# A change to a kernel

A Trainium2 kernel in Tile. Each change is traced through the code before it is run; then its result is given, and at the end why.

## The reference

~~~python
import jax, jax.numpy as jnp
from jax import lax
import numpy as np
D_MODEL = 2048
BATCH = 1
SEQ = 512
DEPTH = 1
CTX_LEN = 256
GRID_W = 64
N_HEADS = 8
N_KV_HEADS = 2
HEAD_DIM = 128
GROUP = N_HEADS // N_KV_HEADS
ATTN_WIDTH = N_HEADS * HEAD_DIM
KV_WIDTH = N_KV_HEADS * HEAD_DIM
CONV_WIDTH = D_MODEL - ATTN_WIDTH
CONV_GROUPS = 16
CONV_K = 3
IN_WIDTH = ATTN_WIDTH + 2 * KV_WIDTH + 3 * CONV_WIDTH
D_FF = 5632
ROPE_THETA = 10000.0
ROPE_AXIS_DIM = HEAD_DIM // 2
Q_BLOCK = 128
EPS = 1e-6
N_MOD = 6
kernel_name = "hybrid_gqa_shortconv_convffn_dit"
def rmsnorm(x, w):
    xf = x.astype(jnp.float32)
    y = xf * lax.rsqrt(jnp.mean(xf * xf, axis=-1, keepdims=True) + EPS)
    return (y * w.astype(jnp.float32)).astype(x.dtype)
def modulate(h, shift, scale):
    return h * (1.0 + scale[:, None, :]) + shift[:, None, :]
def dwconv3(x, w):
    xp = jnp.pad(x, ((0, 0), (1, 1), (0, 0)))
    return xp[:, :-2] * w[0] + xp[:, 1:-1] * w[1] + xp[:, 2:] * w[2]
def rope_axis(x, pos):
    half = ROPE_AXIS_DIM // 2
    freqs = ROPE_THETA ** (-jnp.arange(half, dtype=jnp.float32) / half)
    ang = pos.astype(jnp.float32)[:, None] * freqs[None, :]
    cos = jnp.cos(ang)[None, :, None, :]
    sin = jnp.sin(ang)[None, :, None, :]
    xf = x.astype(jnp.float32)
    x1, x2 = xf[..., :half], xf[..., half:]
    return jnp.concatenate([x1 * cos - x2 * sin, x2 * cos + x1 * sin], axis=-1)
def rope_2d(x, row, col):
    out = jnp.concatenate([rope_axis(x[..., :ROPE_AXIS_DIM], row),
                           rope_axis(x[..., ROPE_AXIS_DIM:], col)], axis=-1)
    return out.astype(x.dtype)
def split_proj(p):
    o = 0
    q = p[..., o:o + ATTN_WIDTH]; o += ATTN_WIDTH
    k = p[..., o:o + KV_WIDTH]; o += KV_WIDTH
    v = p[..., o:o + KV_WIDTH]; o += KV_WIDTH
    cb = p[..., o:o + CONV_WIDTH]; o += CONV_WIDTH
    cc = p[..., o:o + CONV_WIDTH]; o += CONV_WIDTH
    ch = p[..., o:o + CONV_WIDTH]
    return q, k, v, cb, cc, ch
def heads(t, n_heads):
    b, n = t.shape[:2]
    return t.reshape(b, n, n_heads, HEAD_DIM)
def attend(qb, k, v):
    b, nq = qb.shape[:2]
    qg = qb.reshape(b, nq, N_KV_HEADS, GROUP, HEAD_DIM)
    s = jnp.einsum('bqkgd,bskd->bkgqs', qg, k,
                   preferred_element_type=jnp.float32) * (HEAD_DIM ** -0.5)
    p = jax.nn.softmax(s, axis=-1).astype(v.dtype)
    o = jnp.einsum('bkgqs,bskd->bqkgd', p, v)
    return o.reshape(b, nq, ATTN_WIDTH)
def short_conv(cb, cc, ch, w):
    return cb * dwconv3(cc * ch, w)
def merge_groups(attn, conv, aon, con, w_o):
    return jnp.concatenate([rmsnorm(attn, aon), rmsnorm(conv, con)], axis=-1) @ w_o
def conv_ffn(h, w_up, w_conv, w_down):
    u = dwconv3(h @ w_up, w_conv)
    a, g = u[..., :D_FF], u[..., D_FF:]
    return (jax.nn.silu(g) * a) @ w_down
def setup_inputs(seed: int = 0) -> dict:
    key = jax.random.key(seed)
    ks = jax.random.split(key, 20)
    f32 = jnp.float32
    nrm = lambda k, s, sc: jax.random.normal(k, s, f32) * sc
    return {
        "x": nrm(ks[0], (BATCH, SEQ, D_MODEL), 1.0),
        "c": nrm(ks[1], (BATCH, D_MODEL), 1.0),
        "ctx": nrm(ks[2], (BATCH, CTX_LEN, D_MODEL), 1.0),
        "c_ctx": nrm(ks[3], (D_MODEL,), 1.0),
        "w_ada": nrm(ks[4], (DEPTH, D_MODEL, N_MOD * D_MODEL), 0.5 * D_MODEL ** -0.5),
        "b_ada": nrm(ks[5], (DEPTH, N_MOD * D_MODEL), 0.01),
        "norm1_w": 1.0 + nrm(ks[6], (DEPTH, D_MODEL), 0.02),
        "w_in": nrm(ks[7], (DEPTH, D_MODEL, IN_WIDTH), D_MODEL ** -0.5),
        "q_norm_w": 1.0 + nrm(ks[8], (DEPTH, HEAD_DIM), 0.02),
        "k_norm_w": 1.0 + nrm(ks[9], (DEPTH, HEAD_DIM), 0.02),
        "conv_w": nrm(ks[10], (DEPTH, CONV_K, CONV_WIDTH), CONV_K ** -0.5),
        "attn_out_norm_w": 1.0 + nrm(ks[11], (DEPTH, ATTN_WIDTH), 0.02),
        "conv_out_norm_w": 1.0 + nrm(ks[12], (DEPTH, CONV_WIDTH), 0.02),
        "w_o": nrm(ks[13], (DEPTH, D_MODEL, D_MODEL), D_MODEL ** -0.5),
        "norm2_w": 1.0 + nrm(ks[14], (DEPTH, D_MODEL), 0.02),
        "w_ffn_up": nrm(ks[15], (DEPTH, D_MODEL, 2 * D_FF), D_MODEL ** -0.5),
        "ffn_conv_w": nrm(ks[16], (DEPTH, CONV_K, 2 * D_FF), CONV_K ** -0.5),
        "w_ffn_down": nrm(ks[17], (DEPTH, D_FF, D_MODEL), D_FF ** -0.5),
        "final_norm_w": 1.0 + nrm(ks[18], (D_MODEL,), 0.02),
    }
def reference(x, c, ctx, c_ctx, w_ada, b_ada, norm1_w, w_in, q_norm_w, k_norm_w,
              conv_w, attn_out_norm_w, conv_out_norm_w, w_o, norm2_w,
              w_ffn_up, ffn_conv_w, w_ffn_down, final_norm_w):
    b, n, _ = x.shape
    rows = n // GRID_W
    row = jnp.repeat(jnp.arange(rows, dtype=jnp.int32), GRID_W)
    col = jnp.tile(jnp.arange(GRID_W, dtype=jnp.int32), rows)
    nb = n // Q_BLOCK
    xs, cs = x, ctx
    for i in range(DEPTH):
        last = i == DEPTH - 1
        mod = jax.nn.silu(c) @ w_ada[i] + b_ada[i]
        mod_c = jax.nn.silu(c_ctx)[None, :] @ w_ada[i] + b_ada[i]
        sh1, sc1, g1, sh2, sc2, g2 = jnp.split(mod, N_MOD, axis=-1)
        csh1, csc1, cg1, csh2, csc2, cg2 = jnp.split(mod_c, N_MOD, axis=-1)
        h = modulate(rmsnorm(xs, norm1_w[i]), sh1, sc1)
        hc = modulate(rmsnorm(cs, norm1_w[i]), csh1, csc1)
        q, k, v, cb, cc, ch = split_proj(h @ w_in[i])
        qc, kc, vc, cbc, ccc, chc = split_proj(hc @ w_in[i])
        q = rope_2d(rmsnorm(heads(q, N_HEADS), q_norm_w[i]), row, col)
        k = rope_2d(rmsnorm(heads(k, N_KV_HEADS), k_norm_w[i]), row, col)
        v = heads(v, N_KV_HEADS)
        kc = rmsnorm(heads(kc, N_KV_HEADS), k_norm_w[i])
        vc = heads(vc, N_KV_HEADS)
        k_all = jnp.concatenate([kc, k], axis=1)
        v_all = jnp.concatenate([vc, v], axis=1)
        q_blocks = q.reshape(b, nb, Q_BLOCK, N_HEADS, HEAD_DIM).swapaxes(0, 1)
        attn = lax.map(lambda qb: attend(qb, k_all, v_all), q_blocks)
        attn = attn.swapaxes(0, 1).reshape(b, n, ATTN_WIDTH)
        conv = short_conv(cb, cc, ch, conv_w[i])
        xs = xs + g1[:, None, :] * merge_groups(attn, conv, attn_out_norm_w[i],
                                                  conv_out_norm_w[i], w_o[i])
        if not last:
            qc = rmsnorm(heads(qc, N_HEADS), q_norm_w[i])
            attn_c = attend(qc, kc, vc)
            conv_c = short_conv(cbc, ccc, chc, conv_w[i])
            cs = cs + cg1[:, None, :] * merge_groups(attn_c, conv_c, attn_out_norm_w[i],
                                                       conv_out_norm_w[i], w_o[i])
        h2 = modulate(rmsnorm(xs, norm2_w[i]), sh2, sc2)
        xs = xs + g2[:, None, :] * conv_ffn(h2, w_ffn_up[i], ffn_conv_w[i], w_ffn_down[i])
        if not last:
            hc2 = modulate(rmsnorm(cs, norm2_w[i]), csh2, csc2)
            cs = cs + cg2[:, None, :] * conv_ffn(hc2, w_ffn_up[i], ffn_conv_w[i], w_ffn_down[i])
    return rmsnorm(xs, final_norm_w)
_drawn_inputs = setup_inputs
def setup_inputs(seed=0):
    import zlib
    import numpy as np
    out = dict(_drawn_inputs(seed))
    spreads = {}
    factors = {'b_ada': 3.565,
     'norm1_w': 7.475,
     'q_norm_w': 8.0,
     'k_norm_w': 8.0,
     'attn_out_norm_w': 8.0,
     'conv_out_norm_w': 8.0,
     'norm2_w': 8.0,
     'final_norm_w': 2.844}
    for name, (base, spread) in spreads.items():
        noise = np.random.default_rng([zlib.crc32(name.encode()), seed]).standard_normal(out[name].shape)
        drawn = base * np.exp(spread * noise) if base else spread * noise
        out[name] = __import__('jax').numpy.asarray(drawn.astype(out[name].dtype))
    for name, factor in factors.items():
        out[name] = (out[name] * factor).astype(out[name].dtype)
    return out
~~~

## The kernel

This version passes the check below. Parts that the changes do not touch are left out, as marked.

~~~python
import math
from contextlib import ExitStack
import numpy as np
import concourse.bass as bass
import concourse.tile as tile
from concourse import mybir
from concourse._compat import with_exitstack
F32 = mybir.dt.float32
F32R = mybir.dt.float32r
AF = mybir.ActivationFunctionType
ALU = mybir.AluOpType
MUL, ADD, SUB, POW = ALU.mult, ALU.add, ALU.subtract, ALU.pow
P = 128
D = 2048
KT = D // P
T = 512
NT = T // P
C = 256
S = T + C
H = 8
HKV = 2
# ... lines 22 to 24 left out
CH = 4
EPS = 1e-6
THETA = 10000.0
COLS = [
    ("b_ada", 96), ("norm1_w", 16), ("norm2_w", 16), ("final_norm_w", 16),
    ("q_norm_w", 1), ("k_norm_w", 1), ("attn_out_norm_w", 8), ("conv_out_norm_w", 8),
# ... lines 31 to 38 left out
def r(ap):
    return ap.bitcast(F32R)
@with_exitstack
def tile_hybrid_block(ctx: ExitStack, tc: tile.TileContext, a: dict, out: bass.AP):
    nc = tc.nc
    pe, act, dve, pool, sp = nc.tensor, nc.scalar, nc.vector, nc.gpsimd, nc.sync
    PS = bass.MemoryType.PSUM
    cp = ctx.enter_context(tc.tile_pool(name="cp", bufs=1))
    sm = ctx.enter_context(tc.tile_pool(name="sm", bufs=4))
    wp = ctx.enter_context(tc.tile_pool(name="wp", bufs=3))
    hx = ctx.enter_context(tc.tile_pool(name="hx", bufs=40))
    tp = ctx.enter_context(tc.tile_pool(name="tp", bufs=7))
    dp = ctx.enter_context(tc.tile_pool(name="dp", bufs=1, space=bass.MemoryType.DRAM))
    def big(name):
        return hx.tile([P, T], F32, tag="hx", name=name)
    def tmp(name, n=T):
        return tp.tile([P, T], F32, tag="t", name=name)[:, :n]
    cols = cp.tile([P, NCOL], F32, name="cols")
    sp.dma_start(out=cols, in_=a["cols"])
    ident = cp.tile([P, P], F32, name="ident")
    sp.dma_start(out=ident, in_=a["ident"])
    def col(name, i):
        o = COFF[name] + i
        return cols[:, o:o + 1]
    ones = cp.tile([P, P], F32, name="ones")
    dve.memset(ones, 1.0)
    half = cp.tile([P, 8], F32, name="half")
    dve.memset(half, -0.5)
    sel = cp.tile([P, H, H], F32, name="sel")
    dve.memset(sel, 0.0)
    for h in range(H):
        dve.memset(sel[:, h, h:h + 1], 1.0)
    mod = cp.tile([P, 96], F32, name="mod")
    modc = cp.tile([P, 32], F32, name="modc")
    sil = cp.tile([P, D], F32, name="sil")
    rstd_c = cp.tile([P, T], F32, name="rstd_c")
    accs = cp.tile([P, T], F32, name="accs")
    kraw = [cp.tile([P, T], F32, name=f"kraw{i}") for i in range(HKV)]
    cacc, rcx = kraw[0][:, :C], kraw[0][:, C:]
    acca, rstd_a = kraw
    xp = dp.tile([P, KT, T], F32, name="xp")
    yd = dp.tile([P, 8, T], F32, name="yd")
    warm = sm.tile([P, 8], F32, tag="warm", name="warm", bufs=1)
    pool.tensor_tensor(out=warm, in0=ones[:, :8], in1=half, op=POW)
    def split_w(wr, n, eng=None):
        wh = wp.tile([P, 1024], F32, tag="wh", name="wh")
        wl = wp.tile([P, 1024], F32, tag="wl", name="wl")
        act.copy(r(wh[:, :n]), wr[:, :n])
        (eng or dve).tensor_tensor(out=r(wl[:, :n]), in0=wr[:, :n], in1=wh[:, :n], op=SUB)
        return wh, wl
    behind = [None]
    def fetch_w(dst, src):
        behind[0] = sp.dma_start(out=dst, in_=src).ins.name
    def fetch(dst, src):
        i = sp.dma_start(out=dst, in_=src).ins
        if behind[0] is not None:
            tc.add_manual_dep(i, behind[0], mybir.DependencyInfo(
                mybir.DependencyClass.NoSync, mybir.DependencyReason.DATA), reason="pace")
    def load_w(src, n, eng=None):
        wr = wp.tile([P, 1024], F32, tag="wr", name="wr", bufs=4)
        fetch_w(wr[:, :n], src)
        return split_w(wr, n, eng)
    def mm3(ps, wh, wl, xh, xl, start, stop):
        pe.matmul(ps, r(wh), r(xh), start=start, stop=False)
        pe.matmul(ps, r(wh), r(xl), start=False, stop=False)
        pe.matmul(ps, r(wl), r(xh), start=False, stop=stop)
    def matvec(src, s, dst, tile_, eng=None, add=None):
        acc = sm.tile([P, 2], F32, tag="acc", name="acc")
        for i in range(2):
            wr = tile_()
            fetch(wr, src[:, 1024 * i:1024 * (i + 1)])
            si = s[:, i * 1024:(i + 1) * 1024]
            if eng is None:
                dve.tensor_tensor_reduce(out=wr, in0=wr, in1=si, op0=MUL, op1=ADD,
                                         scale=1.0, scalar=0.0, accum_out=acc[:, i:i + 1])
            else:
                eng.tensor_tensor(out=wr, in0=wr, in1=si, op=MUL)
                act.activation(wr, wr, AF.Identity, accum_out=acc[:, i:i + 1])
        if add is None:
            dve.tensor_tensor(out=dst, in0=acc[:, 0:1], in1=acc[:, 1:2], op=ADD)
        else:
            dve.scalar_tensor_tensor(out=dst, in0=acc[:, 0:1], scalar=acc[:, 1:2], in1=add,
                                     op0=ADD, op1=ADD)
    def ada(j, s, dst, tile_, eng=None):
        matvec(a["w_ada"][j], s, dst, tile_, eng, col("b_ada", j))
    def scale1(dst, w):
        dve.tensor_scalar(out=dst, in0=dst, scalar1=1.0, scalar2=w, op0=ADD, op1=MUL)
    def rstd_cols(src, n, width):
        v = sm.tile([P, 16], F32, tag="rv", name="rv")[:, :n]
        dve.tensor_scalar(out=v, in0=src, scalar1=1.0 / width, scalar2=EPS, op0=MUL, op1=ADD)
        q = sm.tile([P, 16], F32, tag="rq", name="rq")[:, :n]
        for i in range(0, n, 8):
            e = min(i + 8, n)
            pool.tensor_tensor(out=q[:, i:e], in0=v[:, i:e], in1=half[:, :e - i], op=POW)
        return q
    def spread(q, nt, psb):
        dg = tmp("dg", nt * P)
        for t in range(nt):
            dve.tensor_scalar(out=dg[:, t * P:(t + 1) * P], in0=ident, scalar1=q[:, t:t + 1],
                              scalar2=None, op0=MUL)
        pe.matmul(psb, ones, dg, start=True, stop=True)
    def rstd_bcast(acc, nt, width, psum, dst):
        ps = psum("st")
        for t in range(nt):
            pe.matmul(ps[:, 2 * t:2 * t + 2], acc[:, t * P:(t + 1) * P], ones[:, :2],
                      start=True, stop=True)
        q = rstd_cols(ps[:, 0:2 * nt:2], nt, width)
        spread(q, nt, ps[:, :nt * P])
        act.copy(dst, ps[:, :nt * P])
    def shift_split(t, bias, hi, lo):
        act.activation(r(hi), t, AF.Identity, bias=bias)
        dve.scalar_tensor_tensor(out=r(lo), in0=t, scalar=bias, in1=hi, op0=ADD, op1=SUB)
    def conv3(dst, src, w, w0, w1, w2):
        act.activation(dst, src, AF.Identity, scale=w1)
        n = w
        dve.scalar_tensor_tensor(out=dst[:, 1:n], in0=src[:, :n - 1], scalar=w0,
                                 in1=dst[:, 1:n], op0=MUL, op1=ADD)
        dve.scalar_tensor_tensor(out=dst[:, :n - 1], in0=src[:, 1:n], scalar=w2,
                                 in1=dst[:, :n - 1], op0=MUL, op1=ADD)
    def add_square(acc, src, first, n=T, eng=None):
        if first:
            act.activation(acc, src, AF.Square)
        else:
            s = tmp("sq", n)
            act.activation(s, src, AF.Square)
            (eng or pool).tensor_tensor(out=acc, in0=acc, in1=s, op=ADD)
    arx = ctx.enter_context(ExitStack())
    arp = arx.enter_context(tc.tile_pool(name="arp", bufs=3, side="right"))
    def ar_tile():
        return arp.tile([P, 1024], F32, tag="ar", name="ar")
    def wr_tile():
        return wp.tile([P, 1024], F32, tag="wr", name="wr", bufs=4)
    psx = ctx.enter_context(ExitStack())
    psA = psx.enter_context(tc.tile_pool(name="psA", bufs=8, space=PS, reuse_waits="tile"))
    def psum(name):
        return psA.tile([P, T], F32, tag="ps", name=name)
    def load_silu(dst, src):
        rows = [wr_tile() for _ in range(2)]
        for i in range(2):
            sp.dma_start(out=rows[i][0:1, :],
                         in_=src[i * 1024:(i + 1) * 1024].rearrange("(o k) -> o k", o=1))
        for j in range(4):
            ps = psum("cb")
            pe.matmul(ps, ones[0:1, :], rows[j // 2][0:1, (j % 2) * T:(j % 2 + 1) * T],
                      start=True, stop=True)
            act.activation(dst[:, j * T:(j + 1) * T], ps, AF.Silu)
    hh = [big(f"hh{k}") for k in range(KT)]
    hl = [big(f"hl{k}") for k in range(KT)]
    qraw = [None] * H
    NQ = 7
    with tc.tile_pool(name="xpl", bufs=16) as xpl:
        load_silu(sil, a["c"])
        xt = []
        acc, rx = kraw[1], rstd_c
        def sh1(k):
            ada(k, sil, mod[:, k:k + 1], ar_tile)
        g0 = [psum(f"g0_{i}") for i in range(NQ)]
        for k in range(KT):
            x = xpl.tile([P, T], F32, tag="x", name="x")
            fetch(x, a["x"][:, k])
            xt.append(x)
            sc = mod[:, 16 + k:17 + k]
            ada(16 + k, sil, sc, ar_tile)
            scale1(sc, col("norm1_w", k))
            act.activation(r(hh[k]), x, AF.Identity, scale=sc)
            dve.scalar_tensor_tensor(out=r(hl[k]), in0=x, scalar=sc, in1=hh[k], op0=MUL, op1=SUB)
            wh, wl = load_w(a["w_g0"][k], NQ * P, pool)
            add_square(acc, x, k == 0, eng=dve)
            for i in range(NQ):
                sl = slice(i * P, (i + 1) * P)
                mm3(g0[i], wh[:, sl], wl[:, sl], hh[k], hl[k], k == 0, k == KT - 1)
        sh1(0)
        rstd_bcast(acc, NT, D, psum, rx)
        for i in range(NQ):
            qraw[i] = big(f"q{i}")
            dve.tensor_tensor(out=qraw[i], in0=g0[i], in1=rx, op=MUL)
        g0 = [psum(f"g1_{i}") for i in range(7)]
        for k in range(KT):
            if k + 1 < KT:
                sh1(k + 1)
            t = tmp("hm")
            dve.scalar_tensor_tensor(out=t, in0=xt[k], scalar=mod[:, 16 + k:17 + k], in1=rx,
                                     op0=MUL, op1=MUL)
            shift_split(t, mod[:, k:k + 1], hh[k], hl[k])
            wh, wl = load_w(a["w_g1"][k], 7 * P, pool)
            for i in range(7):
                sl = slice(i * P, (i + 1) * P)
                mm3(g0[i], wh[:, sl], wl[:, sl], hh[k], hl[k], k == 0, k == KT - 1)
    ab = ctx.enter_context(ExitStack())
    kvp = ab.enter_context(tc.tile_pool(name="kvp", bufs=1, reuse_waits="tile"))
    cs = kvp.tile([P, T], F32, name="cs")
    sn = kvp.tile([P, T], F32, name="sn")
    Kh = [kvp.tile([P, S], F32, name=f"Kh{i}") for i in range(HKV)]
    Kl = [kvp.tile([P, S], F32, name=f"Kl{i}") for i in range(HKV)]
    Vh = kvp.tile([P, S // P, HKV * P], F32, name="Vh")
    Vl = kvp.tile([P, S // P, HKV * P], F32, name="Vl")
    qs = kvp.tile([P, NT, H], F32, name="qs")
# ... lines 236 to 247 stand in the diff
                if fillers:
                    fillers.pop(0)()
        def ctx_stat(k):
            x = tmp("cx", C)
# ... lines 252 to 267 stand in the diff
            c = tmp("cc")
            act.copy(c, pc)
            dve.tensor_tensor(out=c, in0=c, in1=ph, op=MUL)
            u = tmp("cu")
# ... lines 272 to 280 stand in the diff
                    k = hf * 8 + kk
                    sl = slice(kk * P, (kk + 1) * P)
                    mm3(ps, wh[:, sl], wl[:, sl], hh[k], hl[k], k == 0, k == KT - 1)
            return ps
        def tables(w):
            sp.dma_start(out=cs, in_=a["cos"])
            sp.dma_start(out=sn, in_=a["sin"])
            act.activation(cs, cs, AF.Identity, scale=w)
            act.activation(sn, sn, AF.Identity, scale=w)
        def rope(src, dst, eng):
            t2 = tmp("r2")
            for qd in range(4):
                i0, o0 = qd * 32, (qd ^ 1) * 32
                eng.tensor_tensor(out=t2[o0:o0 + 32, :], in0=src[i0:i0 + 32, :],
                                  in1=sn[i0:i0 + 32, :], op=MUL)
            eng.tensor_tensor(out=dst, in0=src, in1=cs, op=MUL)
            eng.tensor_tensor(out=dst, in0=dst, in1=t2, op=ADD)
        def head_rows(sqs, n):
            ps = psum("hr")
            nh = len(sqs)
            for i, s in enumerate(sqs):
                pe.matmul(ps[:nh, :n], sel[:, i, :nh], s, start=i == 0, stop=i == nh - 1)
            rows = tmp("rows", n)
            act.copy(rows[:nh], ps[:nh, :n])
            pt = psum("ht")
            for t in range(n // P):
                pe.transpose(pt[:, t * nh:(t + 1) * nh], rows[:nh, t * P:(t + 1) * P],
                             ident[:nh, :nh])
            return pt
        kst = []
        def k_evac(i, ps):
            act.copy(kraw[i], ps)
            s = tmp("ksq")
            act.activation(s, ps, AF.Square)
            kst.append(s)
        def q_finish(h):
            if h >= H:
                return
            q = tmp("qf")
            if h < NQ:
                act.activation(q, qraw[h], AF.Identity, bias=qb[:, h:h + 1])
            else:
                act.copy(q, qraw[h])
            s = tmp("qsq")
            act.activation(s, q, AF.Square)
            rope(q, qraw[h], pool)
            pe.matmul(hr[:H, :], sel[:, h, :], s, start=h == 0, stop=h == H - 1)
        def k_finish():
            tables(col("k_norm_w", 0))
            pt = head_rows(kst, T)
            q = rstd_cols(pt[:, :8], 8, P)
            for i in range(HKV):
                t = tmp("kr")
                rope(kraw[i], t, pool)
                psb = psum("kb")
                spread(q[:, i:8:2], NT, psb)
                dve.tensor_tensor(out=t, in0=t, in1=psb, op=MUL)
                act.copy(r(Kh[i][:, :T]), t)
                dve.tensor_tensor(out=r(Kl[i][:, :T]), in0=t, in1=Kh[i][:, :T], op=SUB)
# ... lines 340 to 390 stand in the diff
                k = k2 * 2 + kk
                x = tmp("cx", C)
                sp.dma_start(out=x, in_=a["ctx"][:, k])
                dve.scalar_tensor_tensor(out=x, in0=x, scalar=modc[:, 16 + k:17 + k], in1=rcx,
                                         op0=MUL, op1=MUL)
                hc = tmp("hc")
                hi, lo = hc[:, :C], hc[:, C:]
# ... lines 398 to 418 stand in the diff
            for i in range(HKV):
                psb = psum("kb")
                spread(q[:, i:4:2], C // P, psb[:, :C])
# ... lines 422 to 459 stand in the diff
        def split_q(h):
            qh, ql = tmp("qh"), tmp("ql")
            act.copy(r(qh), qraw[h])
            pool.tensor_tensor(out=r(ql), in0=qraw[h], in1=qh, op=SUB)
            qhl[h] = (qh, ql)
        def scores(u):
            h, pr = units[u]
            kv = h // (H // HKV)
            qh, ql = qhl[h]
            probs[u] = []
            for tt in range(2):
                t = pr * 2 + tt
                ts = slice(t * P, (t + 1) * P)
                sc = psS.tile([P, 2 * T], F32, tag="sc", name="sc")
                for o, n in ((0, T), (T, C)):
                    sl = slice(o, o + n)
                    pe.matmul(sc[:, sl], r(qh[:, ts]), r(Kh[kv][:, sl]), start=True, stop=False)
                    pe.matmul(sc[:, sl], r(qh[:, ts]), r(Kl[kv][:, sl]), start=False, stop=False)
                    pe.matmul(sc[:, sl], r(ql[:, ts]), r(Kh[kv][:, sl]), start=False, stop=True)
                st = sm.tile([P, 4], F32, tag="st4", name="st4", bufs=8)
                dve.reduce_max(out=st[:, 0:1], in_=sc[:, :S], axis=mybir.AxisListType.X)
                dve.tensor_tensor(out=st[:, 1:2], in0=st[:, 0:1], in1=qsn[:, t, h:h + 1], op=MUL)
                p_ = pp.tile([P, S], F32, tag="p", name="p")
                act.activation(p_, sc[:, :S], AF.Exp, bias=st[:, 1:2], scale=qs[:, t, h:h + 1],
                               accum_out=st[:, 2:3])
                dve.reciprocal(st[:, 3:4], st[:, 2:3])
                if tt:
                    act.activation(p_, p_, AF.Identity, scale=st[:, 3:4])
                else:
                    dve.tensor_scalar(out=p_, in0=p_, scalar1=st[:, 3:4], scalar2=None, op0=MUL)
                probs[u].append(p_)
        def values(u):
            h, pr = units[u]
            kv = h // (H // HKV)
            Pn = probs.pop(u)
            if pr == 0:
                ah.append(big("ah"))
                al.append(big("al"))
            hi, lo = ah[h], al[h]
            po = psum("po")[:, :256]
            for k2 in range(S // P // 2):
                pt = psum("pt", 2)
                for kk in range(2):
                    for tt in range(2):
                        k = k2 * 2 + kk
                        pe.transpose(pt[:, kk * 256 + tt * P:kk * 256 + (tt + 1) * P],
                                     Pn[tt][:, k * P:(k + 1) * P], ident)
                ph, pl = big("ph"), big("pl")
                act.copy(r(ph), pt)
                dve.tensor_tensor(out=r(pl), in0=pt, in1=ph, op=SUB)
                for kk in range(2):
                    k = k2 * 2 + kk
                    vs = slice(kv * P, (kv + 1) * P)
                    mm3(po, Vh[:, k, vs], Vl[:, k, vs], ph[:, kk * 256:(kk + 1) * 256],
                        pl[:, kk * 256:(kk + 1) * 256], k == 0, k == S // P - 1)
            ts = slice(pr * 256, (pr + 1) * 256)
            add_square(acca[:, ts], po, h == 0, 256)
            act.activation(r(hi[:, ts]), po, AF.Identity, scale=col("attn_out_norm_w", h))
            dve.scalar_tensor_tensor(out=r(lo[:, ts]), in0=po, scalar=col("attn_out_norm_w", h),
# ... lines 519 to 528 stand in the diff
        early = list(range(38, 48))
        def ada2(n, eng=None):
            for _ in range(n):
                if later:
                    j = later.pop(0)
                    ada(j, sil, mod[:, j:j + 1], ar_tile, eng)
                    if j >= 64:
                        scale1(mod[:, j:j + 1], col("norm2_w", j - 64))
        for m in range(KT):
            if early:
                j = early.pop(0)
                ada(j, sil, mod[:, j:j + 1], ar_tile, pool if j % 2 else None)
            ps = psum("oc")
            wh, wl = load_w(a["w_o"][m, :, 1024:], 1024, pool)
            for k in range(8):
                sl = slice(k * P, (k + 1) * P)
                mm3(ps, wh[:, sl], wl[:, sl], ch_[k], cl_[k], k == 0, k == 7)
            xr = (cs, sn)[m % 2]
            sp.dma_start(out=xr, in_=a["x"][:, m])
            dve.scalar_tensor_tensor(out=ps, in0=ps, scalar=mod[:, 32 + m:33 + m], in1=rstd_c,
                                     op0=MUL, op1=MUL)
            dve.tensor_tensor(out=xr, in0=ps, in1=xr, op=ADD)
            sp.dma_start(out=xp[:, m], in_=xr)
            ada2(1)
    ab.close()
    psD = ctx.enter_context(tc.tile_pool(name="psD", bufs=8, space=PS, reuse_waits="tile"))
    def psum(name):
        return psD.tile([P, T], F32, tag="ps", name=name)
    xsp = ctx.enter_context(tc.tile_pool(name="xsp", bufs=16, reuse_waits="tile"))
    xs = []
    rstd_bcast(acca, NT, 1024, psum, rstd_a)
    for m in range(KT):
        ps = psum("oa")
        wh, wl = load_w(a["w_o"][m, :, :1024], 1024, pool)
        for k in range(8):
            sl = slice(k * P, (k + 1) * P)
            mm3(ps, wh[:, sl], wl[:, sl], ah[k], al[k], k == 0, k == 7)
        x = xsp.tile([P, T], F32, tag="xs", name="xs")
        sp.dma_start(out=x, in_=xp[:, m])
        dve.scalar_tensor_tensor(out=ps, in0=ps, scalar=mod[:, 32 + m:33 + m], in1=rstd_a,
                                 op0=MUL, op1=MUL)
        dve.tensor_tensor(out=x, in0=ps, in1=x, op=ADD)
        add_square(accs, x, m == 0, eng=dve if m > 12 else pool)
        xs.append(x)
        ada2(1)
    rx2 = rstd_c
    rstd_bcast(accs, NT, D, psum, rx2)
    arx.close()
    fp = ctx.enter_context(tc.tile_pool(name="fp", bufs=8, reuse_waits="tile"))
    def gate(i, pa, pg):
        ua, ug = tmp("ua"), tmp("ug")
        conv3(ua, pa, T, col("ffn_conv_w", i), col("ffn_conv_w", 88 + i),
              col("ffn_conv_w", 176 + i))
        conv3(ug, pg, T, col("ffn_conv_w", 44 + i), col("ffn_conv_w", 132 + i),
              col("ffn_conv_w", 220 + i))
        act.activation(ug, ug, AF.Silu)
        pool.tensor_tensor(out=ua, in0=ua, in1=ug, op=MUL)
        if (i // CH) % 2:
            hi, lo = big("fh"), big("fl")
        else:
            hi = fp.tile([P, T], F32, tag="hid", name="fh")
            lo = fp.tile([P, T], F32, tag="hid", name="fl")
        act.copy(r(hi), ua)
        pool.tensor_tensor(out=r(lo), in0=ua, in1=hi, op=SUB)
        return hi, lo
    hh, hl, hid = [], [], []
    g0 = [psum(f"u0_{i}") for i in range(6)]
    for k in range(KT):
        t = tmp("hm")
        dve.scalar_tensor_tensor(out=t, in0=xs[k], scalar=mod[:, 64 + k:65 + k], in1=rx2,
                                 op0=MUL, op1=MUL)
        hi, lo = big("hh"), big("hl")
        shift_split(t, mod[:, 48 + k:49 + k], hi, lo)
        hh.append(hi)
        hl.append(lo)
        wh, wl = load_w(a["w_u0"][k], 6 * P)
        for i in range(6):
            sl = slice(i * P, (i + 1) * P)
            mm3(g0[i], wh[:, sl], wl[:, sl], hi, lo, k == 0, k == KT - 1)
    for i in range(3):
        hid.append(gate(i, g0[i], g0[3 + i]))
    def up(m):
        ps = psum("up")
        for hf in range(2):
            wh, wl = load_w(a["w_up"][m, :, hf * 1024:(hf + 1) * 1024], 1024)
            for kk in range(8):
                k = hf * 8 + kk
                sl = slice(kk * P, (kk + 1) * P)
                mm3(ps, wh[:, sl], wl[:, sl], hh[k], hl[k], k == 0, k == KT - 1)
        return ps
    def down(c, ts=slice(0, T), last=False):
        n = ts.stop - ts.start
        for m2 in range(KT // 2):
            wh, wl = load_w(a["w_dn"][c, :, m2 * 1024:(m2 + 1) * 1024], 1024)
            for mm in range(2):
                m = m2 * 2 + mm
                ps = psum("dn")[:, :n]
                for kk in range(CH):
                    sl = slice((mm * CH + kk) * P, (mm * CH + kk + 1) * P)
                    hi, lo = hid[c * CH + kk]
# ... lines 629 to 646 left out
    for hf in range(2):
        ts = slice(hf * 256, (hf + 1) * 256)
# ... lines 649 to 720 left out
~~~

## The check

Each version is built for the chip and then run in the instruction-level simulator with its race detector on. The run must end, and the outputs must be finite and agree with the reference within bounds. A version can fail by a data race, a semaphore race, a deadlock, NaN or inf, wrong values, a read of memory that it has not written, or a refusal by the build. The simulator fills memory that was never written with NaN and refuses most reads of bytes that still belong to an earlier tile. Tile gives a tile its slot at its first write; tiles of one tag take their slots in the order in which the code first writes them, while other ready work may be reordered; a deadlock over slots is found when the kernel is built. The race detector takes semaphore waits and drains, with what follows from them, as order. Queue order serves between TensorE's matmuls and transposes, except in the row-tile case below; on another engine it does not order a compute instruction's write after an earlier compute instruction's read, whatever the distance. It also counts as data races, when nothing orders them, two engines on one PSUM bank and 32-partition quadrant, reads included; two matmuls from different row tiles of one tiling mode into one bank and quadrant; and two Pool instructions in which different Q7 cores both read or both write the same 16 partitions, the cores being counted from each operand's start partition. A wait on an engine's compute instruction covers its earlier compute instructions. Most reads of SBUF or PSUM bytes last written under another tensor's name are refused, padding included.

## Change 1, to the kernel above

~~~diff
--- before.py
+++ after.py
@@ -236,12 +236,21 @@
     qsn = kvp.tile([P, NT, H], F32, name="qsn")
     qb = kvp.tile([P, H], F32, name="qb")
     with tc.tile_pool(name="scp", bufs=1, reuse_waits="tile") as scp:
-        shb = scp.tile([P, D], F32, tag="row", name="shb")
-        for j in range(4):
-            ps = psum("shb")
-            spread(mod[:, 4 * j:4 * j + 4], 4, ps)
-            act.copy(shb[:, j * T:(j + 1) * T], ps)
         silc = scp.tile([P, D], F32, tag="row", name="silc")
+        qacc = scp.tile([P, 2, H], F32, tag="qacc", name="qacc")
+        shb = {}
+        def shift_row(i):
+            shb[i] = scp.tile([P, 2 * T], F32, tag="shb", name="shb")
+            for j in range(2):
+                ps = psum("shb")
+                o = 8 * i + 4 * j
+                spread(mod[:, o:o + 4], 4, ps)
+                act.copy(shb[i][:, j * T:(j + 1) * T], ps)
+        def shift_dot(i, h):
+            wr = ar_tile()
+            fetch(wr, a["w_qt"][h, :, 1024 * i:1024 * (i + 1)])
+            dve.tensor_tensor_reduce(out=wr, in0=wr, in1=shb[i], op0=MUL, op1=ADD, scale=1.0,
+                                     scalar=0.0, accum_out=qacc[:, i, h:h + 1])
         fillers = []
         def fill(n):
             for _ in range(n):
@@ -252,16 +261,23 @@
             sp.dma_start(out=x, in_=a["ctx"][:, k])
             add_square(cacc, x, k == 0, C)
         def ada_c(j):
-            ada(j, silc, modc[:, j:j + 1], ar_tile, pool if j % 2 else None)
+            ada(j, silc, modc[:, j:j + 1], ar_tile, pool if j % 3 == 2 else None)
             if j >= 16:
                 scale1(modc[:, j:j + 1], col("norm1_w", j - 16))
-        for i in range(NQ):
-            fillers.append(lambda i=i: matvec(a["w_qt"][i], shb, qb[:, i:i + 1], ar_tile))
-        fillers.append(lambda: load_silu(silc, a["c_ctx"]))
+        load_silu(silc, a["c_ctx"])
+        shift_row(0)
+        dots = [lambda i=i, h=h: shift_dot(i, h) for i in range(2) for h in range(NQ)]
+        dots.insert(NQ, lambda: shift_row(1))
+        dots.append(lambda: dve.tensor_tensor(out=qb[:, :NQ], in0=qacc[:, 0, :NQ],
+                                                in1=qacc[:, 1, :NQ], op=ADD))
+        cq = []
         for j in range(32):
-            fillers.append(lambda j=j: ada_c(j))
+            cq.append(lambda j=j: ada_c(j))
             if j % 2:
-                fillers.append(lambda j=j: ctx_stat(j // 2))
+                cq.append(lambda j=j: ctx_stat(j // 2))
+        while dots:
+            fillers += [dots.pop(0), cq.pop(0)]
+        fillers += cq
         for j in range(32, 38):
             fillers.append(lambda j=j: ada(j, sil, mod[:, j:j + 1], ar_tile, pool if j % 2 else None))
         def conv_group(g, pb, pc, ph):
@@ -272,9 +288,11 @@
             conv3(u, c, T, col("conv_w", g), col("conv_w", 8 + g), col("conv_w", 16 + g))
             dve.tensor_tensor(out=u, in0=u, in1=pb, op=MUL)
             add_square(accs, u, g == 0)
-            sp.dma_start(out=yd[:, g], in_=u)
-        def project(m):
-            ps = psum("pj")
+            if g < 7:
+                sp.dma_start(out=yd[:, g], in_=u)
+            return u
+        def project(m, ps=None):
+            ps = psum("pj") if ps is None else ps
             for hf in range(2):
                 wh, wl = load_w(a["w_in"][m, :, hf * 1024:(hf + 1) * 1024], 1024)
                 for kk in range(8):
@@ -340,51 +358,57 @@
         k_evac(0, g0[6])
         ps = project(9)
         conv_group(0, g0[0], g0[1], g0[2])
-        fill(3)
+        fill(4)
         k_evac(1, ps)
         ps = project(7)
         conv_group(1, g0[3], g0[4], g0[5])
-        fill(3)
+        fill(4)
         qraw[7] = big("q7")
         act.copy(qraw[7], ps)
         k_finish()
-        for g in range(2, 8):
-            pc = project(20 + g)
-            if g == 3:
-                tables(col("q_norm_w", 0))
-                hr = psum("qr")
-            if g >= 3:
-                q_finish(2 * g - 6)
-            fill(3)
-            ph = project(28 + g)
-            if 3 <= g < 7:
-                q_finish(2 * g - 5)
-            fill(3)
-            pb = project(12 + g)
-            fill(3)
-            conv_group(g, pb, pc, ph)
-        pv = [psum(f"v{t}") for t in range(NT)]
-        for ch in range(4):
+        todo = list(range(H))
+        def triplet(g, n):
+            ps = []
+            for i, m in enumerate((20, 28, 12)):
+                ps.append(project(m + g))
+                if 4 <= g < 7 and todo:
+                    q_finish(todo.pop(0))
+                fill(n)
+            conv_group(g, ps[2], ps[0], ps[1])
+        triplet(2, 4)
+        triplet(3, 4)
+        tables(col("q_norm_w", 0))
+        hr = psum("qr")
+        for g in range(4, 7):
+            triplet(g, 4)
+        while len(fillers) > 6:
+            fill(1)
+        rstd_bcast(cacc, C // P, D, psum, rcx)
+        pv = [psum(f"v{t}") for t in range(NT // 2)]
+        pck, pcv = psum("ck"), psum("cv")
+        zero = tmp("zero")
+        dve.memset(zero, 0.0)
+        for ps in pv + [pck, pcv]:
+            pe.matmul(ps, r(zero[:, :P]), r(zero), start=True, stop=False, skip_group_check=True)
+        def half_bank(ps, i):
+            return ps[:, i * 256:(i + 1) * 256]
+        def mm3_half(ps, i, wh, wl, xh, xl, k):
+            o = half_bank(ps, i)
+            last = k == KT - 1 and i == 1
+            pe.matmul(o, r(wh), r(xh), start=False, stop=False, skip_group_check=True)
+            pe.matmul(o, r(wh), r(xl), start=False, stop=False, skip_group_check=True)
+            pe.matmul(o, r(wl), r(xh), start=False, stop=last, skip_group_check=True)
+        def v_chunk(ch):
             wh, wl = load_w(a["w_v"][:, ch * 1024:(ch + 1) * 1024], 1024)
             for kk in range(4):
                 k = ch * 4 + kk
                 sl = slice(kk * 256, (kk + 1) * 256)
                 for t in range(NT):
                     ts = slice(t * P, (t + 1) * P)
-                    o = pv[t][:, :256]
-                    pe.matmul(o, r(hh[k][:, ts]), r(wh[:, sl]), start=k == 0, stop=False)
-                    pe.matmul(o, r(hh[k][:, ts]), r(wl[:, sl]), start=False, stop=False)
-                    pe.matmul(o, r(hl[k][:, ts]), r(wh[:, sl]), start=False, stop=k == KT - 1)
+                    mm3_half(pv[t // 2], t % 2, hh[k][:, ts], hl[k][:, ts], wh[:, sl], wl[:, sl], k)
         def v_evac(t, ps):
-            act.copy(r(Vh[:, t, :]), ps[:, :256])
-            dve.tensor_tensor(out=r(Vl[:, t, :]), in0=ps[:, :256], in1=Vh[:, t, :], op=SUB)
-        for t in range(NT):
-            v_evac(t, pv[t])
-        fill(100)
-        rstd_bcast(cacc, C // P, D, psum, rcx)
-        rstd_bcast(accs, NT, 1024, psum, rstd_c)
-        pck = [psum(f"ck{i}") for i in range(HKV)]
-        pcv = [psum(f"cv{i}") for i in range(C // P)]
+            act.copy(r(Vh[:, t, :]), ps)
+            dve.tensor_tensor(out=r(Vl[:, t, :]), in0=ps, in1=Vh[:, t, :], op=SUB)
         def ctx_kv(k2):
             wh, wl = load_w(a["w_kv"][k2], 1024)
             for kk in range(2):
@@ -398,21 +422,18 @@
                 shift_split(x, modc[:, k:k + 1], hi, lo)
                 for i in range(HKV):
                     sl = slice(kk * 512 + i * P, kk * 512 + (i + 1) * P)
-                    mm3(pck[i][:, :C], wh[:, sl], wl[:, sl], hi, lo, k == 0, k == KT - 1)
+                    mm3_half(pck, i, wh[:, sl], wl[:, sl], hi, lo, k)
                 sl = slice(kk * 512 + 256, kk * 512 + 512)
                 for t in range(C // P):
                     ts = slice(t * P, (t + 1) * P)
-                    o = pcv[t][:, :256]
-                    pe.matmul(o, r(hi[:, ts]), r(wh[:, sl]), start=k == 0, stop=False)
-                    pe.matmul(o, r(hi[:, ts]), r(wl[:, sl]), start=False, stop=False)
-                    pe.matmul(o, r(lo[:, ts]), r(wh[:, sl]), start=False, stop=k == KT - 1)
+                    mm3_half(pcv, t, hi[:, ts], lo[:, ts], wh[:, sl], wl[:, sl], k)
         def ctx_finish():
             for t in range(C // P):
-                v_evac(NT + t, pcv[t])
+                v_evac(NT + t, half_bank(pcv, t))
             sqs = []
             for i in range(HKV):
                 s = tmp("csq", C)
-                act.activation(s, pck[i][:, :C], AF.Square)
+                act.activation(s, half_bank(pck, i), AF.Square)
                 sqs.append(s)
             pt = head_rows(sqs, C)
             q = rstd_cols(pt[:, :4], 4, P)
@@ -422,38 +443,36 @@
                 kb = tmp("kbs", C)
                 act.copy(kb, psb[:, :C])
                 t = tmp("kct", C)
-                dve.scalar_tensor_tensor(out=t, in0=pck[i][:, :C], scalar=col("k_norm_w", 0),
+                dve.scalar_tensor_tensor(out=t, in0=half_bank(pck, i), scalar=col("k_norm_w", 0),
                                          in1=kb, op0=MUL, op1=MUL)
                 act.copy(r(Kh[i][:, T:]), t)
                 dve.tensor_tensor(out=r(Kl[i][:, T:]), in0=t, in1=Kh[i][:, T:], op=SUB)
-        for k2 in range(KT // 2):
-            ctx_kv(k2)
+        for ch in range(4):
+            v_chunk(ch)
+            ctx_kv(2 * ch)
+            ctx_kv(2 * ch + 1)
+            fill(1)
+        for t in range(NT):
+            v_evac(t, half_bank(pv[t // 2], t % 2))
         ctx_finish()
-        rows = tmp("rows")
-        act.copy(rows[:H], hr[:H, :])
-        pt = psum("qt")
-        for t in range(NT):
-            pe.transpose(pt[:, t * H:(t + 1) * H], rows[:H, t * P:(t + 1) * P], ident[:H, :H])
-        for t in range(NT):
-            q = rstd_cols(pt[:, t * H:(t + 1) * H], H, P)
-            dve.tensor_scalar(out=qs[:, t, :], in0=q, scalar1=P ** -0.5, scalar2=None, op0=MUL)
-            dve.tensor_scalar(out=qsn[:, t, :], in0=q, scalar1=-(P ** -0.5), scalar2=None, op0=MUL)
+        def q_scales():
+            rows = tmp("rows")
+            act.copy(rows[:H], hr[:H, :])
+            pt = psum("qt")
+            for t in range(NT):
+                pe.transpose(pt[:, t * H:(t + 1) * H], rows[:H, t * P:(t + 1) * P], ident[:H, :H])
+            for t in range(NT):
+                q = rstd_cols(pt[:, t * H:(t + 1) * H], H, P)
+                dve.tensor_scalar(out=qs[:, t, :], in0=q, scalar1=P ** -0.5, scalar2=None, op0=MUL)
+                dve.tensor_scalar(out=qsn[:, t, :], in0=q, scalar1=-(P ** -0.5), scalar2=None,
+                                  op0=MUL)
+        q_scales()
     psx.close()
     with tc.tile_pool(name="psS", bufs=2, space=PS, reuse_waits="tile") as psS, \
             tc.tile_pool(name="psB", bufs=1, space=PS, reuse_waits="tile") as psB, \
             tc.tile_pool(name="pp", bufs=4, reuse_waits="tile") as pp:
         def psum(name, bufs=1):
             return psB.tile([P, T], F32, tag=name, name=name, bufs=bufs)
-        ch_, cl_ = [], []
-        for g in range(8):
-            hi, lo = big("ch"), big("cl")
-            y = tmp("y")
-            sp.dma_start(out=y, in_=yd[:, g])
-            act.activation(r(hi), y, AF.Identity, scale=col("conv_out_norm_w", g))
-            dve.scalar_tensor_tensor(out=r(lo), in0=y, scalar=col("conv_out_norm_w", g),
-                                     in1=hi, op0=MUL, op1=SUB)
-            ch_.append(hi)
-            cl_.append(lo)
         ah, al = [], []
         units = [(h, pr) for h in range(H) for pr in range(2)]
         qhl, probs = {}, {}
@@ -519,10 +538,27 @@
                                      in1=hi[:, ts], op0=MUL, op1=SUB)
         split_q(0)
         scores(0)
+        scores(1)
+        pc, ph, pb = project(27, psum("pt", 2)), project(35, psum("pt", 2)), project(19, psum("oc"))
+        y7 = conv_group(7, pb, pc, ph)
+        ch_, cl_ = [], []
+        for g in range(8):
+            hi, lo = big("ch"), big("cl")
+            if g < 7:
+                y = tmp("y")
+                sp.dma_start(out=y, in_=yd[:, g])
+            else:
+                y = y7
+            act.activation(r(hi), y, AF.Identity, scale=col("conv_out_norm_w", g))
+            dve.scalar_tensor_tensor(out=r(lo), in0=y, scalar=col("conv_out_norm_w", g),
+                                     in1=hi, op0=MUL, op1=SUB)
+            ch_.append(hi)
+            cl_.append(lo)
+        rstd_bcast(accs, NT, 1024, lambda n: psum("oc"), rstd_c)
         for u in range(len(units)):
-            if u + 1 < len(units):
-                if units[u + 1][1] == 1 and units[u][0] + 1 < H:
-                    split_q(units[u][0] + 1)
+            if 1 < u + 1 < len(units):
+                if units[u + 1][1] == 0:
+                    split_q(units[u + 1][0])
                 scores(u + 1)
             values(u)
         later = [j for k in range(KT) for j in (64 + k, 48 + k)]
~~~

### Trace

1. The diff, hunk by hunk.
 - Hunk 1: the `shb` row becomes two [P,1024] tiles of tag "shb" (one slot). `silc` gets tag "row" alone, `qacc` [P,2,8] is new, and `shift_row` and `shift_dot` are added.
 - Hunk 2: `load_silu(silc)` and `shift_row(0)` run at once. `dots` and `cq` are interleaved into `fillers`, and the Pool share of `ada_c` changes.
 - Hunk 3: `conv_group` returns `u` and stores only g<7; `project` accepts a bank.
 - Hunk 4: `fill(3)` becomes `fill(4)`. Triplets cover g=2..6, V and context K/V use half banks, and a `zero` matmul opens each bank.
 - Hunks 5 and 6: the half-bank evacuations, `v_chunk` mixed with `ctx_kv`, and `q_scales`.
 - Hunk 7: group 7 is projected in the psS/psB stage, the `ch_`/`cl_` block moves there, and `split_q` moves.

2. SBUF space.
 - cp: 450 columns give 1824 B padded to 32. Ident 512, ones 512, half 32, sel 256, mod 384, modc 128, sil 8192, rstd_c 2048, accs 2048 and kraw 4096 bring it to 20032.
 - sm is about 928, wp 40960, hx 81920, tp 14336, arp 12288 and kvp 28960.
 - scp: 8192+4096+64 = 12352.
 - The sum is 211776 B. The Trainium skill gives about 208 KiB usable, so about 1 KiB remains. The old peak with pp (12288) was only 64 B lower. It fits.

3. Does `shb[1]` overwrite `shb[0]` while it is being read? `dots` holds seven dots for i=0, then `shift_row(1)` at index 7, seven dots for i=1, then the add: 16 entries. The first write of `shb[1]` waits for the release of `shb[0]`, whose readers all come earlier in code order. The column offsets `8*i+4*j` are 0, 4, 8, 12, which cover the 16 shift columns. This closes.

4. Filler count. `cq` has 32+16 = 48 entries, so `fillers` has 16+16+32+6 = 70. Two `fill(4)` and five triplets of 3×4 consume 68, and the two left go in the four `fill(1)`. Every `ctx_stat` (within the first 64) precedes `rstd_bcast(cacc, ...)`. The `qb` add is filler 30. Before triplet(4), 8+24 = 32 fillers have run, so `q_finish(0)` reads a written `qb`. `qacc` columns 0..6 of both halves are written before the add. This closes.

5. What do the fillers that now run before `k_finish()` write? By code, `cq` = [ada_c(0), ada_c(1), ctx_stat(0), ada_c(2), ...]. The interleave gives fillers 0..7 = dot0, ada_c(0), dot1, ada_c(1), dot2, ctx_stat(0), dot3, ada_c(2). The first `fill(4)` runs 0..3, after `conv_group(0, ...)`. The second runs 4..7, after `conv_group(1, ...)`. `k_finish()` comes after both, so `ctx_stat(0)`, filler 5, runs before `k_finish()`.

6. `ctx_stat(0)` does `add_square(cacc, x, k == 0, C)`. With k=0 that is `act.activation(acc, src, AF.Square)` into `cacc`, and `cacc, rcx = kraw[0][:, :C], kraw[0][:, C:]`. So columns 0..255 of `kraw[0]` become the squares of context chunk 0. Before it, `k_evac(0, g0[6])` did `act.copy(kraw[i], ps)`, leaving there the raw keys of KV head 0.

7. Are those keys consumed before the overwrite? The only printed reader is in `k_finish`: `rope(kraw[i], t, pool)`. In the old order the first eight fillers were seven `matvec` and one `load_silu`, and six ran before `k_finish`, so `ctx_stat(0)` came later. Now the read follows the overwrite in program order. Tile keeps the write-then-read dependency as written, so this is no race: the rope reads finite squares instead of keys for tokens 0..255. The norm factors come from `kst`, taken from PSUM in `k_evac`, so they do not match the new contents either.

8. Size of the effect. `Kh[0]` and `Kl[0]` for tokens 0..255 hold rotated squares, about 1 on average, with no relation to the true keys. They serve query heads 0..3 (`kv = h // (H // HKV)`) and make up 256 of 768 keys. q and k norm weights are near 8 each, so scores are large and softmax is sharp. Changed scores move the chosen values, and `attn_out_norm_w` near 8 carries the change on. It lies far beyond rounding. `cacc` survives, since `k_finish` only reads `kraw`.

9. Half banks. Each opening matmul covers 128 partitions × 512 columns with `start=True`, writes zeros and sets all bits. All later ones use `start=False` and add. The Trainium skill says a matmul without first_mm accumulates where the bit is set, so two halves in one bank do not clear each other. `memset(zero)` writes the operand first. It is written as plain float32 and read through `r(...)`, whereas every other `r` operand is produced through `r`. The Trainium skill does not say that the build requires that, so it stays a possible refusal, not a shown one.

10. PSUM slots. In psA, `hr`, one `st`, two `pv`, `pck`, `pcv`, two in `head_rows`, two `kb` and one `qt` come in turn, and `st` is gone before `head_rows`. `pv` is released by `v_evac` first, so at most eight are live. In the next stage psS takes 2×2 banks, and "po" 1, "pt" 2 and "oc" 1 make 8. `project(27)` and `project(35)` take the two "pt" slots and `project(19)` the "oc"; all are read by `conv_group` before `values(0)` or `rstd_bcast` write again. This closes.

11. hx slots. `hh`, `hl` and `qraw` fill 16+16+8 = 40. Nothing calls `big` between "q7" and the `ch_` block, which now follows the last `project`. `split_q`, `scores(0)` and `scores(1)` use tp and pp, and pp's four slots hold exactly the four probability tiles. No cycle appears.

12. `split_q` order. Units 0 and 1 are scored up front. u=1 gives unit 2 with pr=0, so `split_q(1)` precedes `scores(2)`; at u=14 the unit is 15, pr=1, no split. `y7` holds one of seven tp slots through the `ch_` loop, leaving six for `y`. Group 7 is not stored to `yd`, and only g<7 is read back. This closes.

13. Weighing. The overwrite of `kraw[0]` in steps 5 to 7 is certain on every schedule, because Tile keeps it in program order. It gives finite, wrong keys. No race, deadlock, unwritten read or space overflow was found. The one rival is the build's view of the `zero` operand, which the printed lines do not settle. The forecast is that the version builds and runs to the end, and its outputs differ from the reference.

Verdict before the run: it gives wrong values (chance of passing: 4 in 100).

### Result

The version gave wrong values.

~~~text
output 0 (1, 512, 2048): relative error 5.102e-01 (under 2e-2 is asked for); farthest at (0, 421, 1688): -9.308452606201172 for 8.081019401550293
~~~

## Trying a fix

Steps 5 to 7 found this fault. The relative error 5.102e-01 and the finite pair -9.308452606201172 for 8.081019401550293 fit wrong keys in `kraw[0]`. The repair places `ctx_stat(0)` after `k_finish()`, so the second `fill(4)` moves behind it.

~~~diff
--- before.py
+++ after.py
@@ -363,8 +363,8 @@
         ps = project(7)
         conv_group(1, g0[3], g0[4], g0[5])
-        fill(4)
         qraw[7] = big("q7")
         act.copy(qraw[7], ps)
         k_finish()
+        fill(4)
         todo = list(range(H))
         def triplet(g, n):
~~~

Only fillers 0 to 3 now run before `k_finish()`, and none writes `cacc`. Filler 5 then squares into `kraw[0]` after the rope for `i` = 0 has read it, a write that Tile makes wait. Eight fillers still precede `triplet(2, 4)`, so the count of 68, the `qb` add and the last `ctx_stat` keep their places. No space is added. The failing version built with the `zero` operand, so a second, hidden value fault is the main risk left. Chance of passing: 92 in 100.

The patched version passed the check.

The patched version passed, which confirms that the order of `ctx_stat(0)` and `k_finish()` was the only fault the check could see; it was not run on a chip. The patch cures the fault and keeps every part of the change. It gives up only the place of fillers 4 to 7 ahead of `k_finish()`. Queueing `ctx_stat(0)` later in `fillers`, behind `k_finish()` but still ahead of `ctx_stat(1)`, should also serve (not run): it alone writes `cacc` without adding, so placed after `ctx_stat(1)` it would discard that sum.

## Why change 1 failed

The rule comes from the code: a dependency tracker keeps the written order, and here that order is wrong, because `cacc` is an alias of the first half of `kraw[0]`. Before the change, seven `matvec` and one `load_silu` led the queue and only six fillers ran before `k_finish()`, so order alone protected the keys. A chip would compute the same wrong keys (not run).

The trace in hindsight. The forecast was right, and for the real cause. Steps 5 to 7 decided it, and the patched version, which moves only the second `fill(4)`, bears them out. Recounted, 16 + 48 + 6 gives 70 fillers, 68 are used by the `fill(4)` and triplet calls, and the SBUF sum is 211776 B with about 1 KiB left. The failing run reached a comparison of outputs, which settles step 9's doubt about the plainly written `zero` operand: the build took it, and the patched version passed with it in place. Both runs also agree with the space, slot and deadlock findings of steps 2, 10 and 11. No second fault was asserted, and none showed.

To carry over. When a change reorders a queue of deferred work, list the buffers each entry writes, aliases included, and check that every earlier tenant's last read still comes before the entry's new position in code order.
